# A change to a kernel

A Trainium2 kernel in Tile for eight cores. Each change is traced through the code before it is run; then its result is given, and at the end why.

## The inputs

From the reference program:

~~~python
D_MODEL = 1024
BATCH = 1
SEQ = 256
DEPTH = 2
CTX_LEN = 256
GRID_W = 64
N_HEADS = 8
QK_NOPE_DIM = 128
QK_ROPE_DIM = 64
V_HEAD_DIM = 128
Q_LORA_RANK = 256
KV_LORA_RANK = 256
ROPE_BASE = 10000.0
Q_BLOCK = 128
MLA_SCALE = (QK_NOPE_DIM + QK_ROPE_DIM) ** -0.5
MLA_WIDTH = N_HEADS * V_HEAD_DIM
S5_WIDTH = 1024
S5_GROUP = 16
S5_GROUPS = S5_WIDTH // S5_GROUP
S5_STATE = 64
DT_MIN = 1e-3
DT_MAX = 1e-1
D_FF = 2816
FFN_RESIDUAL_WEIGHT = 0.5
N_ADA = 9
EPS = 1e-6
IN_SPLITS = (Q_LORA_RANK, KV_LORA_RANK, QK_ROPE_DIM, S5_WIDTH, D_MODEL)
IN_COLS = Q_LORA_RANK + KV_LORA_RANK + QK_ROPE_DIM + S5_WIDTH + 2 * D_MODEL
kernel_name = "hybrid_mla_s5_macaron_dit"
~~~

The reference program's inputs, by name, type and shape, before any split over the cores:

~~~text
x: bfloat16 [1, 256, 1024]
c: bfloat16 [1, 1024]
ctx: bfloat16 [1, 256, 1024]
c_ctx: bfloat16 [1024]
ada_w: bfloat16 [2, 1024, 9216]
ada_b: bfloat16 [2, 9216]
norm_pre: bfloat16 [2, 3, 1024]
norm_post: bfloat16 [2, 3, 1024]
ffn_w_gate: bfloat16 [2, 2, 1024, 2816]
ffn_w_up: bfloat16 [2, 2, 1024, 2816]
ffn_w_down: bfloat16 [2, 2, 2816, 1024]
w_in: bfloat16 [2, 1024, 3648]
q_norm: bfloat16 [2, 256]
w_uq: bfloat16 [2, 256, 1536]
kv_norm: bfloat16 [2, 256]
w_ukv: bfloat16 [2, 256, 2048]
w_o_mla: bfloat16 [2, 1024, 1024]
s5_a_re: bfloat16 [2, 2, 64, 64]
s5_a_im: bfloat16 [2, 2, 64, 64]
s5_log_dt: bfloat16 [2, 2, 64]
s5_b_re: bfloat16 [2, 2, 64, 64, 16]
s5_b_im: bfloat16 [2, 2, 64, 64, 16]
s5_c_re: bfloat16 [2, 2, 64, 16, 64]
s5_c_im: bfloat16 [2, 2, 64, 16, 64]
s5_d: bfloat16 [2, 1024]
glu_w: bfloat16 [2, 1024, 1024]
glu_b: bfloat16 [2, 1024]
w_o_s5: bfloat16 [2, 1024, 1024]
w_out: bfloat16 [2, 1024, 1024]
~~~

## The kernel

This version passes the check below. Parts that the changes do not touch are left out, as marked.

~~~python
import math
import ml_dtypes
import numpy as np
import concourse.bass as bass
import concourse.tile as tile
from concourse import mybir
BF = mybir.dt.bfloat16
F32 = mybir.dt.float32
F16 = mybir.dt.float16
I32 = mybir.dt.int32
AF = mybir.ActivationFunctionType
OP = mybir.AluOpType
AX = mybir.AxisListType
PSUM = bass.MemoryType.PSUM
GROUPS = [list(range(8))]
ALL = ("core_a", "core_b", "hbm")
P = 128
DEPTH = 2
# ... lines 19 to 22 left out
T = 32
N = 256
NCH = 32
# ... lines 26 to 47 left out
def _tables():
# ... lines 49 to 59 left out
    ident = np.eye(128)
# ... lines 61 to 69 left out
def kernel(tc: tile.TileContext, ins: dict, outs: list) -> None:
    nc = tc.nc
    out = outs[0]
    V, S, G, PE, SY = nc.vector, nc.scalar, nc.gpsimd, nc.tensor, nc.sync
# ... lines 74 to 77 left out
    with es:
        cp = es.enter_context(tc.tile_pool(name="cst", bufs=1))
        wp = es.enter_context(tc.tile_pool(name="wts", bufs=1))
        fp = es.enter_context(tc.tile_pool(name="ffw", bufs=2))
        xp = es.enter_context(tc.tile_pool(name="xch", bufs=1))
        ap_ = es.enter_context(tc.tile_pool(name="act", bufs=1))
        s5p = es.enter_context(tc.tile_pool(name="s5w", bufs=1))
        pp = es.enter_context(tc.tile_pool(name="ps", bufs=6, space=PSUM))
        ps_ = es.enter_context(tc.tile_pool(name="pst", bufs=2, space=PSUM))
# ... lines 87 to 91 left out
        def sm_ps(name):
            return ps_.tile([P, 512], F32, name=name, tag="sm")
        cbf_h = const("cbf", np.concatenate([ident_np, np.ones((128, 128)), _eps_rows(bf)], 1).astype(bf))
        pid = SY.partition_id()
# ... lines 96 to 115 stand in the diff
        LDEP = mybir.DependencyInfo(mybir.DependencyClass.Sync, mybir.DependencyReason.DATA)
        def push(key, dst, src, us):
            LQ.append((key, dst, src, us))
        def pop(after=None):
            key, dst, src, us = LQ.pop(0)
            if dst is None:
                src()
                return 0.0
            ins_ = SY.dma_start(out=dst, in_=src)
            if after is not None:
                tc.add_manual_dep(ins_.ins, after.ins.name, LDEP, reason="load behind a send")
            return us
        def release(quota, after):
            while LQ and quota > 0.3:
                quota -= pop(after)
        def need(key):
            while any(e[0] == key for e in LQ):
                pop()
        adapair = wp.tile([P, 8, 1024], BF, name="adapair", tag="wout")
# ... lines 135 to 160 left out
        def load_mixer(l):
# ... lines 162 to 168 left out
            for i, base in enumerate((576, 1600, 2624)):
                for h in range(2):
                    push(key, w["ugg"][:, i, 4 * h:4 * h + 4], win[:, 4 * h:4 * h + 4, bass.ds(pid * 128 + base, 128)], 0.75)
            w["uq"] = wp.tile([P, 2, 256], BF, name="wuq", tag="wuq")
            push(key, w["uq"][:, :, 0:192], ins["w_uq"][l].rearrange("(k p) c -> p k c", p=P), 0.3)
            w["ukv"] = wp.tile([P, 2, 256], BF, name="wukv", tag="wukv")
            push(key, w["ukv"][:], ins["w_ukv"][l].rearrange("(k p) c -> p k c", p=P), 0.4)
            wk = wp.tile([P, 8, 256], BF, name="wk", tag="wk")
            src = w["lat"][:, :, 512:576]
            def derive():
                V.tensor_copy(wk[:, :, 0:128].rearrange("p k (h c) -> p k h c", h=2), src.unsqueeze(2).to_broadcast([P, 8, 2, 64]))
                sv = src.rearrange("p k (a b c) -> p k a b c", a=2, b=2)
                for h in range(2):
                    dv = wk[:, :, 128 + 64 * h:192 + 64 * h].rearrange("p k (a b c) -> p k a b c", a=2, b=2)
                    for b in range(2):
                        V.tensor_copy(dv[:, :, :, b], sv[:, :, :, 1 - b])
            def derive_q():
                sv = w["uq"][:, :, 128:192].rearrange("p k (a b c) -> p k a b c", a=2, b=2)
                dv = w["uq"][:, :, 192:256].rearrange("p k (a b c) -> p k a b c", a=2, b=2)
                for b in range(2):
                    V.tensor_copy(dv[:, :, :, b], sv[:, :, :, 1 - b])
# ... lines 190 to 207 stand in the diff
        ffw = {}
        ffw[0, 0] = load_ffn(0, 0)
        pop()
        pop()
        SY.dma_start(out=rowsA[48:120, :], in_=adb[0])
        SY.dma_start(out=rowsA[0:48, :], in_=ins["norm_pre"].rearrange("l s (k p) -> (l s k) p", p=P))
        need(("ffn", 0, 0))
        SY.dma_start(out=rowsD[0:16, :], in_=ins["s5_a_re"].rearrange("l d (q g) n -> (l d q) (g n)", g=2))
        SY.dma_start(out=rowsD[16:32, :], in_=ins["s5_a_im"].rearrange("l d (q g) n -> (l d q) (g n)", g=2))
        SY.dma_start(out=ldt[:], in_=ins["s5_log_dt"].rearrange("l d (q g) -> (l d q) g", g=2))
        SY.dma_start(out=rowsD[32:34, :], in_=ins["glu_b"][:])
        SY.dma_start(out=rowsD[34:36, :], in_=ins["s5_d"][:])
        def turned(src, n, name):
            t = cp.tile([P, n], F32, name=name)
            ps = ps_.tile([P, P], BF, name="tps", tag="sm")
            PE.transpose(ps[:, 0:n], src, ident[0:n, 0:n])
# ... lines 224 to 226 left out
        for s in ("c", "x"):
            X[s] = ap_.tile([P, 8, T], F32, name=f"X{s}", tag=f"X{s}", bufs=2)
# ... lines 229 to 233 left out
        def exchange(dst, src, stream, quota=1.6, **pat):
            with tc.collective(replica_groups=GROUPS, shared_outs=[dst], sems=1, stream=stream) as cc:
                (recv,) = cc.sems
                n = cc.remote_dma_broadcast_einops(dst, src, remote_sem=recv, **pat)
                trig = cc.last_trigger
                cc.wait_inc(recv, n, acquire=[dst])
# ... lines 240 to 243 left out
        def mod_send(l, sub):
            need(("ada", l, sub))
            w = adaw[l, sub]
            mps = sm_ps("mps")
            mv = mps[:, 0:6].rearrange("p (i v) -> p i v", v=2)
            for i in range(3):
                for k in range(8):
                    PE.matmul(mv[:, i], w[:, k, 128 * i:128 * i + 128], silc[:, k], start=(k == 0), stop=(k == 7))
            msend = ap_.tile([P, 3, 2], F32, name="msend", tag="msend")
            V.tensor_scalar(msend[:], mv, 0.5, None, OP.mult)
            mrecv = cp.tile([P, 24, 2], F32, name=f"mrecv{l}{sub}")
            exchange(mrecv[:].rearrange("p (r i) v -> p r (i v)", r=8), msend[:].rearrange("p i v -> p (i v)"), "mod", 0,
                     repeat="R p f -> S p R f")
            return mrecv
        def mod_use(l, sub, mrecv, which=("c", "x")):
            bias = adab[l][:, 24 * sub:24 * sub + 24]
            mt = mrecv[:].rearrange("p (m k) v -> p m k v", m=3)
            for s in which:
                if l == 1 and s == "c" and sub == 2:
                    continue
                vi = ("x", "c").index(s)
                md = cp.tile([P, 24], F32, name=f"M{l}{s}{sub}")
                V.tensor_tensor(md[:], mrecv[:, :, vi], bias, OP.add)
                A = cp.tile([P, 8], F32, name=f"A{l}{s}{sub}")
                V.scalar_tensor_tensor(A[:], md[:, 8:16], 1.0, npre8[:, l, sub], OP.add, OP.mult)
                mods[l, s, sub] = [A, md[:, 0:8], md[:, 16:24], None]
# ... lines 270 to 308 left out
        def enter(l, s, sub):
            A, B = mods[l, s, sub][0:2]
# ... lines 311 to 317 left out
            V.tensor_tensor(h[:], xa[:], bk(B), OP.add)
            H[s] = h
            HR[s] = gather_h(h, s)
        def tail(l, s, sub, make, e, nxt):
# ... lines 322 to 330 left out
            xn = ap_.tile([P, 8, T], F32, name=f"X{s}", tag=f"X{s}", bufs=2)
            V.tensor_tensor(xn[:], X[s][:], yg[:], OP.add)
            X[s] = xn
            if nxt is not None:
                yield from enter(nxt[0], s, nxt[1])
# ... lines 336 to 348 stand in the diff
            h = xp.tile([P, 8, T], F16, name="hs", tag="hs" + s)
            V.tensor_tensor(h[:], X[s][:], bt(rt[:]), OP.mult)
            HR[s] = gather_h(h, s)
        def modulate(s):
# ... lines 353 to 359 stand in the diff
            wg, wu, wd = ffw[l, f]
            act = ap_.tile([P, 3, N], BF, name="act", tag="act" + s)
            for m in range(3):
                mw = 128 if m < 2 else 96
                gu = mm_ps("gu")
                for i, wt in enumerate((wg, wu)):
                    for k in range(8):
                        mi = PE.matmul(gu[0:mw, 256 * i:256 * i + 256], wt[:, k, 128 * m:128 * m + mw], hr[:, :, k, :],
                                  start=(k == 0), stop=(k == 7))
                    if i == 0:
                        sg = ap_.tile([P, N], BF, name="sg", tag="sg", bufs=2)
                        S.activation(sg[0:mw], gu[0:mw, 0:256], AF.Silu)
                        fill(0.9)
# ... lines 373 to 375 left out
                fill(0.9)
                yield
            need(("ffd", l, f))
            snd = xp.tile([P, 8, 8, T], BF, name="snd", tag="snd" + s)
            for m2 in range(4):
                dps = mm_ps("dps")
                for j in range(2):
                    dm = 2 * m2 + j
                    for k in range(3):
                        kw = 128 if k < 2 else 96
                        PE.matmul(dps[:, 256 * j:256 * j + 256], wd[0:kw, k, 128 * dm:128 * dm + 128], act[0:kw, k],
                                  start=(k == 0), stop=(k == 2))
                dst = snd[:, :, 2 * m2:2 * m2 + 2, :].rearrange("p s m t -> p m s t")
                src = dps[:].rearrange("p (m s t) -> p m s t", m=2, s=8)
                if m2 < 3:
                    (V.tensor_copy if m2 == 1 else S.copy)(dst, src)
                    fill(0.5)
                    yield
                else:
                    V.tensor_copy(dst[:, 0], src[:, 0])
                    S.copy(dst[:, 1], src[:, 1])
# ... lines 397 to 399 left out
        def summed(s):
            def make():
                yps = sm_ps("yps")
                for r in range(8):
# ... lines 404 to 420 stand in the diff
        def s5_load(l):
            b = s5p.tile([P, 2, 8, 16], BF, name="s5b", tag=f"s5b{l}")
            c = s5p.tile([P, 2, 2, 64], BF, name="s5c", tag=f"s5c{l}")
            for i, nm in enumerate(("re", "im")):
# ... lines 425 to 436 stand in the diff
            ki = s5p.tile([P, 512], I32, name="ki", tag="s5q4")
            kf = s5p.tile([P, 512], F32, name="kf", tag="s5q5")
            a2 = s5p.tile([P, 512], F32, name="ang2", tag="s5q3")
            c = 0.25 + w / 1900
            V.tensor_scalar(ki[:, 0:w], ang, 1.0 / (2 * math.pi), None, OP.mult)
# ... lines 442 to 444 left out
            V.scalar_tensor_tensor(ang, kf[:, 0:w], -2 * math.pi, ang, OP.mult, OP.add)
# ... lines 446 to 449 left out
            V.tensor_scalar(a2[:, 0:w], ang, 1.5707, -2 * math.pi, OP.is_gt, OP.mult)
            yield c
            V.scalar_tensor_tensor(a2[:, 0:w], ang, math.pi / 2, a2[:, 0:w], OP.add, OP.add)
            S.activation(dst_c, a2[:, 0:w], AF.Sin)
            yield 2 * c
        f72 = lambda t: t.rearrange("p a b -> p (a b)")
# ... lines 456 to 461 stand in the diff
        ldtT = s5p.tile([P, 16], F32, name="ldtT")
        def s5_first():
            late["D"] = turned(rowsD[:], 36, "colD")
            are, aim = late["D"][:, 0:16], late["D"][:, 16:32]
            ldt2 = s5p.tile([16, 2, 64], BF, name="ldt2", tag="s5q3")
            V.tensor_copy(ldt2[:], ldt[:].unsqueeze(2).to_broadcast([16, 2, 64]))
            tps3 = ps_.tile([P, 16], BF, name="tps3", tag="sm")
            PE.transpose(tps3[:], ldt2[:].rearrange("p g n -> p (g n)"), ident[0:16, 0:16])
            V.tensor_copy(ldtT[:], tps3[:])
            dt, r, th, t1 = [sm[:, i] for i in range(4)]
# ... lines 472 to 474 left out
            rt = s5p.tile([P, 9, 16], F32, name="s5rt", tag="s5q3")
            tb = taus[:, 0:9].unsqueeze(2).to_broadcast([P, 9, 16])
            V.tensor_tensor(rt[:], r.unsqueeze(1).to_broadcast([P, 9, 16]), tb, OP.mult)
# ... lines 478 to 483 stand in the diff
            yield from sincos(f72(pw[:, 1]), f72(pw[:, 0]), f72(at[:]), 144)
            V.tensor_scalar(t2, t1, -1.0, 1.0, OP.mult, OP.add)
            V.reciprocal(t3, t2)
            V.scalar_tensor_tensor(em1, t1, 2.0, t3, OP.mult, OP.mult)
            V.tensor_scalar(er, em1, 1.0, None, OP.add)
            yield 0.9
            S.activation(s2, at[:, 1], AF.Sin, scale=0.5)
            V.tensor_tensor(t2, are, are, OP.mult)
            V.tensor_tensor(t3, aim, aim, OP.mult)
            V.tensor_tensor(t2, t2, t3, OP.add)
            V.reciprocal(den, t2)
            yield 0.9
            V.tensor_tensor(t1, s2, s2, OP.mult)
            V.scalar_tensor_tensor(t1, t1, -2.0, er, OP.mult, OP.mult)
            V.tensor_tensor(nr, t1, em1, OP.add)
            V.tensor_tensor(ni, er, pw[:, 1, 1], OP.mult)
            yield 0.9
            V.tensor_tensor(t1, nr, are, OP.mult)
            V.tensor_tensor(t2, ni, aim, OP.mult)
            V.tensor_tensor(t1, t1, t2, OP.add)
            V.tensor_tensor(fr, t1, den, OP.mult)
            yield 0.9
            V.tensor_tensor(t1, ni, are, OP.mult)
            V.tensor_tensor(t2, nr, aim, OP.mult)
            V.tensor_tensor(t1, t1, t2, OP.subtract)
            V.tensor_tensor(fi, t1, den, OP.mult)
# ... lines 510 to 516 stand in the diff
                br, bi = [s5raw[l][0][:, i].rearrange("p a c -> p c a") for i in range(2)]
                frb = fr[:, 8 * l:8 * l + 8].unsqueeze(1).to_broadcast([P, 16, 8])
                fib = fi[:, 8 * l:8 * l + 8].unsqueeze(1).to_broadcast([P, 16, 8])
                o = slice(8 * l, 8 * l + 8)
                V.tensor_tensor(bt1[:], br, frb, OP.mult)
                V.tensor_tensor(bt2[:], bi, fib, OP.mult)
                V.tensor_tensor(Bd[:, 0, :, o], bt1[:], bt2[:], OP.subtract)
                yield 0.6
                V.tensor_tensor(bt1[:], br, fib, OP.mult)
# ... lines 526 to 537 stand in the diff
            yield 0.6
            rot = s5p.tile([P, 2, 8, 64], BF, name="s5rot", tag="s5rot")
            yield from sincos(f72(rot[:, 1]), f72(rot[:, 0]), f72(ph[:]), 512)
            rho = s5p.tile([P, 8, 32], F32, name="s5rho", tag="s5rho")
            V.tensor_copy(rho[:], mag[:, 8, 8 * l:8 * l + 8].unsqueeze(2).to_broadcast([P, 8, 32]))
# ... lines 543 to 609 stand in the diff
                        if h == 0:
                            S.copy(K0[o, d, o], kv[o, 0, o])
                            S.copy(Kb[o, d, 1:4, o], kv[o, 1:4, o])
                        else:
                            S.copy(Kb[o, d, 4:8, o], kv[o, :, o])
# ... lines 615 to 622 stand in the diff
        qrow = cp.tile([P, 1], F32, name="qrow")
        qtab_h = const("qtab", qt_np.astype(bf))
        ktab_h = const("ktab", np.stack([kc_np, ks_np], 1).astype(bf))
        qtab = cp.tile([P, N], BF, name="qtab")
        ktab = cp.tile([P, 2, T], BF, name="ktab")
        def late_consts():
            SY.dma_start(out=qmask[:], in_=qm_h[:])
            SY.dma_start(out=qrow[:], in_=qrow_h[:])
            SY.dma_start(out=qtab[:], in_=qtab_h[:])
            SY.dma_start(out=ktab[:], in_=ktab_h[:][:, :, bass.ds(pid * T, T)])
        def mixer(l):
# ... lines 634 to 641 left out
            u = ap_.tile([P, 2, N], BF, name="u", tag="u", bufs=1)
# ... lines 643 to 685 left out
            def inputs(s):
                si = segs.index(s)
                ups = mm_ps("ups")
                for k in range(8):
                    PE.matmul(ups[:, 0:N], w["ugg"][:, 0, k], hr[s][:, :, k, :], start=(k == 0), stop=(k == 7))
                S.copy(u[:, si], ups[:, 0:N])
                for q in range(4):
                    V.tensor_scalar(um[:, q, si], u[:, si], qmask[:, q:q + 1], None, OP.mult)
            def gates(s):
                gps = mm_ps("gps")
                for i in range(2):
                    for k in range(8):
                        mi = PE.matmul(gps[:, N * i:N * i + N], w["ugg"][:, 1 + i, k], hr[s][:, :, k, :], start=(k == 0), stop=(k == 7))
                release(1.2, mi)
                gt = ap_.tile([P, 2, N], BF, name="gt", tag="gt" + s, bufs=1)
                S.activation(gt[:].rearrange("p a n -> p (a n)"), gps[:], AF.Tanh, scale=0.5)
                gate[s] = gt
# ... lines 703 to 709 stand in the diff
                Win = s5w[l]["Win"]
                if i == 0:
                    st["b"] = mm_ps("bri")
                    st["bs"] = s5p.tile([P, 2, 8, NCH], BF, name="bs", tag="s5q3")
                si = segs.index(s)
                for d in range(2):
                    for q in range(4):
                        c0 = 256 * i + NCH * (4 * d + q)
                        for j in range(8):
                            uv = um[:, q, si].rearrange("p (k j) -> p k j", j=8)[:, :, j]
                            if d == 1:
                                uv = uv[:, ::-1]
                            mi = PE.matmul(st["b"][:, c0:c0 + NCH], Win[:, d, i, j], uv, start=(j == 0), stop=(j == 7))
                release(1.2, mi)
                S.copy(st["bs"][:, i].rearrange("p a k -> p (a k)"), st["b"][:, 256 * i:256 * i + 256])
            def scan(s):
                sw = s5w[l]
# ... lines 727 to 742 stand in the diff
                yield
                if s == "x":
                    for i, xx in enumerate((x1, x2)):
                        cr = ap_.tile([P, 8], F32, name="carry", tag=f"carry{i}")
                        V.tensor_tensor(cr[:], rho[:, :, 1], z[:, 0, i, :, NCH - 1], OP.mult)
                        yield
                        V.tensor_tensor(xx[:, :, 0], xx[:, :, 0], cr[:], OP.add)
# ... lines 750 to 752 left out
                for i, xx in enumerate((x1, x2)):
                    V.tensor_tensor_scan(fl(z[:, si, i]), fl(rho[:]), fl(xx[:]), 0.0, OP.mult, OP.add)
                    yield
                j0 = NCH - 1 if last and s == "c" else 0
                n = NCH - j0 if s == "c" else NCH - 1
                k0 = kk.start + j0
                cs = rot[:, :, :, k0:k0 + n]
                b4 = [P, 2, 8, n]
                p12, p34 = r12[:, :, :, 0:n], r34[:, :, :, 0:n]
                V.tensor_tensor(p12, z[:, si, 0, :, j0:j0 + n].unsqueeze(1).to_broadcast(b4), cs, OP.mult)
                yield
                V.tensor_tensor(p34, z[:, si, 1, :, j0:j0 + n].unsqueeze(1).to_broadcast(b4), cs[:, ::-1], OP.mult)
                yield
                V.tensor_tensor(so[:, 0, :, k0 + 1:k0 + 1 + n], p12[:, 0], p34[:, 0], OP.subtract)
                yield
# ... lines 768 to 774 stand in the diff
                uv = u[:, si].rearrange("p (k j) -> p k j", j=8)
                PE.matmul(yps[:, 0:N], Kb[:, 0, 0], u[:, si], start=True, stop=False, **mmk)
                for d in range(2):
                    for tau in range(1, 8):
                        if d == 0:
                            PE.matmul(yv[:, :, tau:8], Kb[:, 0, tau], uv[:, :, 0:8 - tau], start=False, stop=False, **mmk)
                        else:
                            mi = PE.matmul(yv[:, :, 0:8 - tau], Kb[:, 1, tau], uv[:, :, tau:8], start=False, stop=False, **mmk)
# ... lines 783 to 789 stand in the diff
                    for i in range(2):
                        for d in range(2):
                            sv = so[:, i, 4 * d + q, cols(s)]
                            if d == 1:
                                sv = sv[:, ::-1]
# ... lines 795 to 801 stand in the diff
                g1 = ap_.tile([P, N], F32, name="g1", tag="g1")
                S.activation(g1[:], yv1, AF.Square)
                V.tensor_scalar(g1[:], g1[:], 0.044715, 1.0, OP.mult, OP.add)
                V.tensor_tensor(g1[:], g1[:], yv1, OP.mult)
                S.activation(g1[:], g1[:], AF.Tanh, scale=0.7978845608028654)
                zt = xp.tile([P, N], BF, name="zt", tag="zt" + s)
                V.scalar_tensor_tensor(zt[:], g1[:], 1.0, yv1, OP.add, OP.mult)
# ... lines 809 to 812 left out
            def keys(s):
                si = segs.index(s)
                kps = mm_ps("knp")
                for k in range(2):
                    PE.matmul(kps[:, 0:N], w["ukv"][:, k, 0:128], lat[s][:, 2 + k], start=(k == 0), stop=(k == 1))
                for c2 in range(2):
                    for k in range(2):
                        PE.matmul(kps[:, N + 128 * c2:N + 128 * c2 + 128], lat[s][:, 2 + k, 128 * c2:128 * c2 + 128], w["ukv"][:, k, 128:256],
# ... lines 821 to 823 left out
            def queries(s):
                if "dq" not in st:
                    w["derive_q"]()
                    st["dq"] = True
                qps = mm_ps("qps")
                for i in range(2):
                    for k in range(2):
                        PE.matmul(qps[:, N * i:N * i + N], w["uq"][:, k, 128 * i:128 * i + 128], lat[s][:, k], start=(k == 0), stop=(k == 1))
                qn = ap_.tile([P, 2, N], F16, name="qn", tag="qn", bufs=1)
                S.copy(qn[:, 0], qps[:, 0:N])
                if s == "x":
                    V.tensor_tensor(qn[:, 1], qps[:, N:2 * N], qtab[:], OP.mult)
                else:
                    V.tensor_scalar(qn[:, 1], qps[:, N:2 * N], qrow[:, 0:1], None, OP.mult)
                kq[s] = qn
# ... lines 839 to 858 left out
            def attend(s):
                nk = 2 if s == "c" else 4
                pT = ap_.tile([P, 4, N], BF, name="pT", tag="pT", bufs=1)
                for qc, (pe, dg) in enumerate(att[s]):
# ... lines 863 to 865 left out
                    dst = pT[:, 0:nk, 128 * qc:128 * qc + 128]
                    src = tp[:, 0:128 * nk].rearrange("p (c q) -> p c q", c=nk)
# ... lines 868 to 883 left out
            def glu(s):
# ... lines 885 to 897 left out
            def mla_out(s):
                yp = mm_ps("yp")
                for r in range(8):
                    PE.matmul(yp[:, 0:N], w["omla"][:, r], orc[s][:, r], start=(r == 0), stop=(r == 7))
                ya = ap_.tile([P, N], F32, name="ya", tag="ya" + s)
                V.scalar_tensor_tensor(ya[:], gate[s][:, 0], 1.0, yp[:, 0:N], OP.add, OP.mult)
                st["ya", s] = ya
            def s5_out(s):
                yp = mm_ps("yp2")
                for r in range(8):
                    PE.matmul(yp[:, 0:N], w["os5"][:, r], zzr[s][:, r], start=(r == 0), stop=(r == 7))
                yb = ap_.tile([P, N], F32, name="yb", tag="g1")
                V.scalar_tensor_tensor(yb[:], gate[s][:, 1], 1.0, yp[:, 0:N], OP.add, OP.mult)
                ysn = xp.tile([P, 8, T], BF, name="ysn", tag="ysn" + s)
                V.scalar_tensor_tensor(ysn[:].rearrange("p s t -> p (s t)"), yb[:], 0.25, st["ya", s][:], OP.mult, OP.add)
                yr = xp.tile([P, 8, T], BF, name="yr", tag="yr" + s)
                exchange(yr[:], ysn[:], "s" + s, rearrange="R p S t -> S p R t")
# ... lines 915 to 920 stand in the diff
                            PE.matmul(wps[:, T * mo:T * mo + T], w["out"][:, r, 128 * mo:128 * mo + 128], yrc[s][:, r], start=(r == 0), stop=(r == 7))
                    return wps[:, 0:256]
                return make
# ... lines 924 to 929 left out
        def weave(pattern, **gens):
            for ch in pattern:
                next(gens[ch], None)
            run(*gens.values())
        ENG = mybir.EngineType
        with tc.manual_schedule(engines={ENG.PE, ENG.Activation, ENG.DVE}):
            colC = turned(rowsC[:], 16, "colC")
            silt = cp.tile([P, 16], F32, name="silt")
            S.activation(silt[:], colC[:], AF.Tanh, scale=0.5)
            silc = cp.tile([P, 8, 2], BF, name="silc")
# ... lines 940 to 942 left out
            for k in range(8):
                PE.transpose(xps[:, k], xin[:, 128 * k:128 * k + 128], ident[0:64, 0:64])
# ... lines 945 to 947 left out
            mr00 = mod_send(0, 0)
# ... lines 949 to 953 left out
            need(("ffd", 0, 0))
            SY.dma_start(out=rowsB[0:72, :], in_=adb[1])
            SY.dma_start(out=rowsB[72:120, :], in_=ins["norm_post"].rearrange("l s (k p) -> (l s k) p", p=P))
            SY.dma_start(out=rowsB[120:124, :], in_=ins["q_norm"].rearrange("l (i p) -> (l i) p", p=P))
            SY.dma_start(out=rowsB[124:128, :], in_=ins["kv_norm"].rearrange("l (i p) -> (l i) p", p=P))
            s5raw = {l: s5_load(l) for l in range(DEPTH)}
            adaw[0, 1] = load_ada(0, 1)
            need(("ada", 0, 1))
            late_consts()
# ... lines 963 to 970 stand in the diff
            colB = turned(rowsB[:], P, "colB")
            adab[1] = colB[:, 0:72]
# ... lines 973 to 976 left out
            next(kx)
            mr01 = mod_send(0, 1)
            next(kx)
            next(kx)
            tc_ = tail(0, "c", 0, summed("c"), 0, (0, 1))
            next(tc_)
            next(kx)
            mod_use(0, 1, mr01)
            next(tc_)
            next(kx)
            next(kx)
            next(kx)
            next(tc_, None)
# ... lines 990 to 997 stand in the diff
            m.inputs("c")
            tx = tail(0, "x", 0, summed("x"), 0, (0, 1))
            next(tx)
            m.states("c", 0)
            next(tx)
            m.states("c", 1)
# ... lines 1004 to 1016 stand in the diff
            m.attend("c")
            sx = m.scan("x")
# ... lines 1019 to 1022 left out
            m.queries("x")
            m.intra("x")
            m.glu("c")
# ... lines 1026 to 1029 left out
            m.s5_out("c")
# ... lines 1031 to 1033 left out
            next(tc_)
            m.glu("x")
            next(tc_)
            m.mla_out("x")
            run(tc_)
# ... lines 1039 to 1045 stand in the diff
            next(kc)
# ... lines 1047 to 1053 stand in the diff
            weave("kkktktkkktkk", k=core(1, 0, "c"), t=tail(0, "x", 2, summed("x"), 0, (1, 0)))
            mod_use(1, 1, mr11)
            weave("kkktktkkktkk", k=core(1, 0, "x"), t=tail(1, "c", 0, summed("c"), 0, (1, 1)))
            mr12 = mod_send(1, 2)
            mod_use(1, 2, mr12, ("x",))
# ... lines 1059 to 1063 left out
            next(tx)
            m.states("c", 0)
            next(tx)
# ... lines 1067 to 1096 left out
        of = xp.tile([P, 8, 256], BF, name="of", tag="hrc")
# ... lines 1098 to 1100 left out
~~~

## The check

Each version is built for the chip and then run in the instruction-level simulator with its race detector on. The run must end, and the outputs must be finite and agree with the reference within bounds. A version can fail by a data race, a semaphore race, a deadlock, NaN or inf, wrong values, a read of memory that it has not written, or a refusal by the build. The simulator fills memory that was never written with NaN and refuses most reads of bytes that still belong to an earlier tile. Tile gives a tile its slot at its first write; tiles of one tag take their slots in the order in which the code first writes them, while other ready work may be reordered; a deadlock over slots is found when the kernel is built.

## Change 1, to the kernel above

~~~diff
--- before.py
+++ after.py
@@ -96,20 +96,28 @@
         warm = cp.tile([P, 1], F32, name="warm")
         V.memset(warm[:], 0.0)
         S.activation(warm[:], warm[:], AF.Tanh)
+        CA = s5p.tile([P, 2, 9, 2, 16, 8], BF, name="s5CA")
+        PT = s5p.tile([P, 8, 2, 16, 8], BF, name="s5PT")
+        Bm = s5p.tile([P, 2, 8, 2, 16], BF, name="s5Bm")
+        Kb = s5p.tile([P, 2, 8, P], BF, name="s5Kb")
+        G.memset(CA[:], 0.0)
+        V.memset(PT[:], 0.0)
+        V.memset(Bm[:], 0.0)
+        V.memset(Kb[:], 0.0)
         rowsA = cp.tile([P, P], BF, name="rowsA")
         rowsB = cp.tile([P, P], BF, name="rowsB")
         rowsC = cp.tile([16, P], BF, name="rowsC")
         rowsD = cp.tile([36, P], BF, name="rowsD")
         V.memset(rowsA[:], 0.0)
+        cbf = cp.tile([P, 352], BF, name="cbf")
+        S.dma_start(out=cbf[:], in_=cbf_h[:])
         S.dma_start(out=rowsC[0:8, :], in_=ins["c"].rearrange("o (k p) -> (o k) p", p=P))
         S.dma_start(out=rowsC[8:16, :], in_=ins["c_ctx"].rearrange("(k p) -> k p", p=P))
-        cbf = cp.tile([P, 352], BF, name="cbf")
-        S.dma_start(out=cbf[:], in_=cbf_h[:])
         ident, ones = cbf[:, 0:128], cbf[:, 128:256]
         epst = cbf[:, 256:352].rearrange("p (e t) -> p e t", e=3)
         xin = xp.tile([2 * T, 1024], BF, name="xin", tag="os")
-        S.dma_start(out=xin[0:T, :], in_=ins["ctx"][0])
-        S.dma_start(out=xin[T:2 * T, :], in_=ins["x"][0])
+        SY.dma_start(out=xin[0:T, :], in_=ins["ctx"][0])
+        SY.dma_start(out=xin[T:2 * T, :], in_=ins["x"][0])
         adb = ins["ada_b"].rearrange("l (i p) -> l i p", p=P)
         ldt = cp.tile([16, 2], BF, name="ldt")
         LQ = []
@@ -190,18 +198,19 @@
             w["derive"], w["derive_q"] = derive, derive_q
             w["wk"] = wk
             return w
-        def load_mixer2(l):
+        def load_mixer2(l, part):
             w = mixw[l]
-            key2 = ("mix2", l)
-            for nm, src_ in (("omla", "w_o_mla"), ("glu", "glu_w"), ("os5", "w_o_s5")):
-                w[nm] = wp.tile([P, 8, 128], BF, name="w" + nm, tag="w" + nm)
-                v = ins[src_][l].rearrange("(k p) c -> p k c", p=P)
-                for h in range(2):
-                    push(key2, w[nm][:, 4 * h:4 * h + 4], v[:, 4 * h:4 * h + 4], 0.75)
-            w["out"] = wp.tile([P, 8, 1024], BF, name="wout", tag="wout")
-            v = ins["w_out"][l].rearrange("(k p) c -> p k c", p=P)
-            for k in range(8):
-                push(key2, w["out"][:, k], v[:, k], 0.8)
+            if part == 0:
+                for nm, src_ in (("omla", "w_o_mla"), ("glu", "glu_w"), ("os5", "w_o_s5")):
+                    w[nm] = wp.tile([P, 8, 128], BF, name="w" + nm, tag="w" + nm)
+                    v = ins[src_][l].rearrange("(k p) c -> p k c", p=P)
+                    for h in range(2):
+                        push(("mix2", l), w[nm][:, 4 * h:4 * h + 4], v[:, 4 * h:4 * h + 4], 0.75)
+            else:
+                w["out"] = wp.tile([P, 8, 1024], BF, name="wout", tag="wout")
+                v = ins["w_out"][l].rearrange("(k p) c -> p k c", p=P)
+                for k in range(8):
+                    push(("out", l), w["out"][:, k], v[:, k], 0.8)
         adaw = {}
         adaw[0, 0] = load_ada(0, 0)
         need(("ada", 0, 0))
@@ -336,13 +345,14 @@
         FQ = []
         def fill(us):
             while FQ and us > 0:
-                c = next(FQ[0], None)
+                c = next(FQ[0][1], None)
                 if c is None:
                     FQ.pop(0)
                 else:
                     us -= c
-        def drain_fill():
-            fill(1e9)
+        def drain(name):
+            while any(e[0] == name for e in FQ):
+                fill(0.01)
         late = {}
         def start(s):
             rt = norm_in(s)
@@ -353,7 +363,10 @@
             A, B = mods[0, s, 0][0:2]
             for k in range(8):
                 hk = HR[s][:, :, k, :]
-                V.tensor_scalar(hk, hk, A[:, k:k + 1], B[:, k:k + 1], OP.mult, OP.add)
+                if k % 2 == 0:
+                    V.tensor_scalar(hk, hk, A[:, k:k + 1], B[:, k:k + 1], OP.mult, OP.add)
+                else:
+                    S.activation(hk, hk, AF.Identity, bias=B[:, k:k + 1], scale=A[:, k:k + 1])
         def core(l, f, s):
             need(("ffn", l, f))
             hr = HR[s]
@@ -404,17 +417,6 @@
                     PE.matmul(yps[:, 0:256], ident, RC[s][:, r], start=(r == 0), stop=(r == 7))
                 return yps[:, 0:256]
             return make
-        FQ = []
-        def fill(us):
-            while FQ and us > 0:
-                c = next(FQ[0], None)
-                if c is None:
-                    FQ.pop(0)
-                else:
-                    us -= c
-        def drain_fill():
-            fill(1e9)
-        late = {}
         mixw = {}
         s5w = {}
         E = V
@@ -425,12 +427,6 @@
                 SY.dma_start(out=b[:, i], in_=ins["s5_b_" + nm][l].rearrange("d (q g) n c -> (g n) (d q) c", g=2))
                 SY.dma_start(out=c[:, i], in_=ins["s5_c_" + nm][l].rearrange("d g c n -> (g c) d n"))
             return b, c
-        CA = s5p.tile([P, 2, 2, 9, 4, 2, 16], BF, name="s5CA")
-        Bm = s5p.tile([P, 2, 2, 4, 2, 16], BF, name="s5Bm")
-        Kb = s5p.tile([P, 2, 8, P], BF, name="s5Kb")
-        G.memset(CA[:], 0.0)
-        G.memset(Bm[:], 0.0)
-        G.memset(Kb[:], 0.0)
         taus = s5p.tile([P, 64], F32, name="taus")
         G.iota(taus[:], pattern=[[1, 64]], base=0, channel_multiplier=0, allow_small_or_imprecise_dtypes=True)
         def sincos(dst_s, dst_c, ang, w):
@@ -456,6 +452,7 @@
         sm = s5p.tile([P, 16, 16], F32, name="s5sm")
         pw = s5p.tile([P, 2, 9, 16], F32, name="s5pw")
         pwb = s5p.tile([P, 2, 9, 16], BF, name="s5pwb")
+        pwr = s5p.tile([P, 2, 8, 2, 2, 4], BF, name="s5pwr")
         mag = s5p.tile([P, 9, 16], F32, name="s5mag")
         at = s5p.tile([P, 9, 16], F32, name="s5at")
         Bd = s5p.tile([P, 2, 16, 16], BF, name="s5B")
@@ -478,6 +475,7 @@
             V.tensor_tensor(at[:], th.unsqueeze(1).to_broadcast([P, 9, 16]), tb, OP.mult)
             S.activation(mag[:], rt[:], AF.Exp)
             S.activation(t1, r, AF.Tanh, scale=0.5)
+            S.activation(warm[:], warm[:], AF.Silu)
         def s5_early():
             are, aim = late["D"][:, 0:16], late["D"][:, 16:32]
             (dt, r, th, t1, t2, t3, em1, er, s2, nr, ni, den, fr, fi) = [sm[:, i] for i in range(14)]
@@ -510,7 +508,11 @@
             yield 0.9
             V.tensor_tensor(pwb[:, 0], pw[:, 0], mag[:], OP.mult)
             V.tensor_tensor(pwb[:, 1], pw[:, 1], mag[:], OP.mult)
-            yield 0.4
+            for d in range(2):
+                src = pwb[:, :, 0:8].rearrange("p i t (l d q) -> p i t l d q", l=2, d=2)[:, :, :, :, d]
+                for i in range(2):
+                    V.tensor_copy(pwr[:, i, :, :, d], src[:, i, ::-1] if d == 0 else src[:, i])
+            yield 1.0
             bt1 = s5p.tile([P, 16, 8], F32, name="s5bt1", tag="s5q4")
             bt2 = s5p.tile([P, 16, 8], F32, name="s5bt2", tag="s5q5")
             for l in range(DEPTH):
@@ -526,12 +528,35 @@
                 V.tensor_tensor(bt2[:], bi, frb, OP.mult)
                 V.tensor_tensor(Bd[:, 1, :, o], bt1[:], bt2[:], OP.add)
                 yield 0.6
-        def s5_params(l):
-            c = s5raw[l][1]
+        def s5_in(l):
+            w = s5w[l]
+            Win = w["Win"] = s5p.tile([P, 2, 2, 8, P], BF, name="s5Win", tag="s5Win")
+            lo = slice(8 * l, 8 * l + 8)
+            b4 = [P, 4, 16, 8]
+            for i in range(2):
+                for jh in range(2):
+                    js = slice(4 * jh, 4 * jh + 4)
+                    pr, pi = [pwr[:, a, js, l].rearrange("p t d q -> p t (d q)").unsqueeze(2).to_broadcast(b4) for a in range(2)]
+                    bR, bI = [Bd[:, a, :, lo].unsqueeze(1).to_broadcast(b4) for a in range(2)]
+                    e1 = s5p.tile([P, 5, 16, 8], BF, name="s5e1", tag="s5e1")
+                    e2 = s5p.tile([P, 5, 16, 8], BF, name="s5e2", tag="s5e2")
+                    V.tensor_tensor(e1[:, 0:4], pr, bR if i == 0 else bI, OP.mult)
+                    V.tensor_tensor(e2[:, 0:4], pi, bI if i == 0 else bR, OP.mult)
+                    yield 0.7
+                    for h in range(2):
+                        o = slice(64 * h, 64 * h + 64)
+                        V.tensor_tensor(PT[o, js, h], e1[o, 0:4], e2[o, 0:4], OP.subtract if i == 0 else OP.add)
+                    yield 9.0
+                    for d in range(2):
+                        wps = ps_.tile([P, 4, P], F32, name="wps", tag="sm")
+                        for j4 in range(4):
+                            for q in range(4):
+                                PE.matmul(wps[32 * q:32 * q + 32, j4], PT[:, 4 * jh + j4, :, :, 4 * d + q].rearrange("p g c -> p (g c)"),
+                                          ident, start=True, stop=True, tile_position=(0, 32 * q), skip_group_check=True)
+                        (V.tensor_copy if d else S.copy)(Win[:, d, i, js], wps[:])
+                    yield 0.5
+        def s5_rot(l):
             w = s5w[l] = {}
-            Win = s5p.tile([P, 2, 2, 8, P], BF, name="s5Win", tag="s5Win")
-            PT = s5p.tile([P, 2, 8, 4, 2, 16], BF, name="s5PT", tag="s5PT")
-            G.memset(PT[:], 0.0)
             ph = s5p.tile([P, 8, 64], F32, name="s5ph", tag="s5ph")
             V.tensor_tensor(ph[:], at[:, 8, 8 * l:8 * l + 8].unsqueeze(2).to_broadcast([P, 8, 64]),
                             taus[:].unsqueeze(1).to_broadcast([P, 8, 64]), OP.mult)
@@ -543,67 +568,51 @@
             V.memset(rho[:, :, 0:1], 0.0)
             w["rot"], w["rho"] = rot, rho
             yield 0.4
-            cdup = s5p.tile([P, 2, 2, 2, 64], BF, name="s5cd", tag="s5q4")
+        def s5_out(l):
+            c = s5raw[l][1]
+            lo = slice(8 * l, 8 * l + 8)
+            cdup = s5p.tile([P, 2, 2, 2, 64], BF, name="s5cd", tag="s5cd")
             V.tensor_copy(cdup[:], c[:].unsqueeze(3).to_broadcast([P, 2, 2, 2, 64]))
-            CT = s5p.tile([P, 2, 2, 16, 4], BF, name="s5CT", tag="s5CT")
-            for d in range(2):
-                for i in range(2):
-                    cps = ps_.tile([P, P], BF, name="cps", tag="sm")
-                    PE.transpose(cps[:], cdup[:, i, d].rearrange("p u n -> p (u n)"), ident)
-                    cv = cps[:].rearrange("p (q g c) -> p q g c", q=4, g=2)
-                    S.copy(CT[0:64, i, d].rearrange("p c q -> p q c"), cv[0:64, :, 0])
-                    S.copy(CT[64:128, i, d].rearrange("p c q -> p q c"), cv[64:128, :, 1])
-                yield 0.3
-            def scatter(dst, src, scale):
+            for h in range(2):
+                o = slice(64 * h, 64 * h + 64)
+                V.tensor_copy(Bm[o, :, :, h], Bd[o, :, :, lo].rearrange("p i c a -> p i a c"))
+            CT = s5p.tile([P, 2, 16, 8], BF, name="s5CT", tag="s5CT")
+            yield 9.0
+            cps = ps_.tile([P, 2, 2, P], BF, name="cps", tag="sm")
+            for i in range(2):
+                for d in range(2):
+                    PE.transpose(cps[:, i, d], cdup[:, i, d].rearrange("p u n -> p (u n)"), ident)
+            for i in range(2):
+                cv = cps[:, i].rearrange("p d (q g c) -> p (d q) g c", q=4, g=2)
                 for h in range(2):
                     o = slice(64 * h, 64 * h + 64)
-                    S.activation(dst[o, :, :, h], src[o].rearrange("p t c q -> p t q c"), AF.Copy, scale=scale)
-            for d in range(2):
-                lo = 8 * l + 4 * d
-                pr = pwb[:, 0, :, lo:lo + 4].unsqueeze(2).to_broadcast([P, 9, 16, 4])
-                pi = pwb[:, 1, :, lo:lo + 4].unsqueeze(2).to_broadcast([P, 9, 16, 4])
-                cr = CT[:, 0, d].unsqueeze(1).to_broadcast([P, 9, 16, 4])
-                ci = CT[:, 1, d].unsqueeze(1).to_broadcast([P, 9, 16, 4])
-                bR, bI = Bd[:, 0, :, lo:lo + 4], Bd[:, 1, :, lo:lo + 4]
-                for h in range(2):
-                    S.copy(Bm[64 * h:64 * h + 64, d, 0, :, h], bR[64 * h:64 * h + 64].rearrange("p c q -> p q c"))
-                    S.copy(Bm[64 * h:64 * h + 64, d, 1, :, h], bI[64 * h:64 * h + 64].rearrange("p c q -> p q c"))
-                prj, pij = pwb[:, 0, 0:8, lo:lo + 4], pwb[:, 1, 0:8, lo:lo + 4]
-                if d == 0:
-                    prj, pij = prj[:, ::-1], pij[:, ::-1]
-                prj = prj.unsqueeze(2).to_broadcast([P, 8, 16, 4])
-                pij = pij.unsqueeze(2).to_broadcast([P, 8, 16, 4])
-                bRb = bR.unsqueeze(1).to_broadcast([P, 8, 16, 4])
-                bIb = bI.unsqueeze(1).to_broadcast([P, 8, 16, 4])
-                for n, dst, x0, y0, x1, y1, op, sc in (
-                        (9, CA[:, d, 0], pr, cr, pi, ci, OP.subtract, 1.0),
-                        (9, CA[:, d, 1], pr, ci, pi, cr, OP.add, -1.0),
-                        (8, PT[:, 0], prj, bRb, pij, bIb, OP.subtract, 1.0),
-                        (8, PT[:, 1], prj, bIb, pij, bRb, OP.add, 1.0)):
-                    e1 = s5p.tile([P, 9, 16, 4], BF, name="s5e1", tag="s5e1", bufs=2)
-                    e2 = s5p.tile([P, 9, 16, 4], BF, name="s5e2", tag="s5e2")
-                    V.tensor_tensor(e1[:, 0:n], x0, y0, OP.mult)
-                    yield 0.4
-                    V.tensor_tensor(e2[:, 0:n], x1, y1, OP.mult)
-                    yield 0.5
-                    V.tensor_tensor(e1[:, 0:n], e1[:, 0:n], e2[:, 0:n], op)
-                    scatter(dst, e1[:, 0:n], sc)
-                    yield 0.4
-                for i in range(2):
-                    for jh in range(2):
-                        wps = ps_.tile([P, 4, P], BF, name="wps", tag="sm")
-                        for j4 in range(4):
-                            PE.transpose(wps[:, j4], PT[:, i, 4 * jh + j4].rearrange("p q g c -> p (q g c)"), ident)
-                        V.tensor_copy(Win[:, d, i, 4 * jh:4 * jh + 4], wps[:])
-                        yield 0.4
-            K0 = s5p.tile([P, 2, P], BF, name="s5K0", tag="s5e1", bufs=2)
+                    S.activation(CT[o, i].rearrange("p c a -> p a c"), cv[o, :, h], AF.Copy, scale=1.0 - 2.0 * i)
+            yield 0.3
+            for i in range(2):
+                for t0, n in ((0, 4), (4, 5)):
+                    ts = slice(t0, t0 + n)
+                    b4 = [P, n, 16, 8]
+                    pr, pi = [pwb[:, a, ts, lo].unsqueeze(2).to_broadcast(b4) for a in range(2)]
+                    cr, ci = [CT[:, a].unsqueeze(1).to_broadcast(b4) for a in range(2)]
+                    e1 = s5p.tile([P, 5, 16, 8], BF, name="s5e1", tag="s5e1")
+                    e2 = s5p.tile([P, 5, 16, 8], BF, name="s5e2", tag="s5e2")
+                    V.tensor_tensor(e1[:, 0:n], pr, cr if i == 0 else ci, OP.mult)
+                    V.tensor_tensor(e2[:, 0:n], pi, ci if i == 0 else cr, OP.mult)
+                    yield 0.8
+                    for h in range(2):
+                        o = slice(64 * h, 64 * h + 64)
+                        V.tensor_tensor(CA[o, i, ts, h], e1[o, 0:n], e2[o, 0:n], OP.add if i == 0 else OP.subtract)
+                    yield 0.8
+            yield 9.0
+            K0 = s5p.tile([P, 2, P], BF, name="s5K0", tag="s5K0")
             V.memset(K0[:], 0.0)
             for d in range(2):
+                dq = slice(4 * d, 4 * d + 4)
                 for h in range(2):
                     kps = sm_ps("kps")
                     for i in range(2):
-                        PE.matmul(kps[:], Bm[:, d, i].rearrange("p q g c -> p (q g c)"),
-                                  CA[:, d, i, 4 * h:4 * h + 4].rearrange("p a q g c -> p (a q g c)"), start=(i == 0), stop=(i == 1))
+                        PE.matmul(kps[:], Bm[:, i, dq].rearrange("p q g c -> p (q g c)"),
+                                  CA[:, i, 4 * h:4 * h + 4, :, :, dq].rearrange("p a g c q -> p a q (g c)"), start=(i == 0), stop=(i == 1))
                     kv = kps[:].rearrange("p (a m) -> p a m", a=4)
                     for q in range(4):
                         o = slice(32 * q, 32 * q + 32)
@@ -615,8 +624,9 @@
                     yield 0.2
             V.tensor_tensor(K0[:, 0], K0[:, 0], K0[:, 1], OP.add)
             V.scalar_tensor_tensor(Kb[:, 0, 0], ident, late["D"][:, 34 + l:35 + l], K0[:, 0], OP.mult, OP.add)
-            w["CA"], w["Win"], w["Kb"] = CA, Win, Kb
             yield 0.4
+        def s5_all(l):
+            return [(("rot", l), s5_rot(l)), (("in", l), s5_in(l)), (("out", l), s5_out(l))]
         qmask = cp.tile([P, 4], F32, name="qmask")
         qm_h = const("qm", (np.arange(128)[:, None] // 32 == np.arange(4)[None, :]).astype(np.float32))
         qrow_h = const("qrow", (np.arange(128)[:, None] < 64).astype(np.float32))
@@ -703,7 +713,7 @@
             cols = lambda s: slice(NCH * segs.index(s), NCH * segs.index(s) + NCH)
             def states(s, i):
                 if "b" not in st:
-                    drain_fill()
+                    drain(("in", l))
                     st["z"] = s5p.tile([P, 2, 2, 8, NCH], BF, name="z12", tag="s5ph")
                     st["so"] = s5p.tile([P, 2, 8, 64], BF, name="so", tag="so")
                     G.memset(st["so"][:, :, :, 0:1], 0.0)
@@ -727,16 +737,15 @@
                 rot, rho = sw["rot"], sw["rho"]
                 z, so, bs = st["z"], st["so"], st["bs"]
                 kk = cols(s)
-                r12 = s5p.tile([P, 2, 8, NCH], BF, name="r12", tag="s5q4")
-                r34 = s5p.tile([P, 2, 8, NCH], BF, name="r34", tag="s5q5")
+                t1, t2 = [s5p.tile([P, 512], F32, name=nm, tag=tg) for nm, tg in (("t1", "s5q4"), ("t2", "s5q5"))]
+                r12, r34 = [t[:, 0:256].bitcast(BF).rearrange("p (i a k) -> p i a k", i=2, a=8) for t in (t1, t2)]
                 cs = rot[:, :, :, kk]
                 b4 = [P, 2, 8, NCH]
                 V.tensor_tensor(r12[:], bs[:, 0].unsqueeze(1).to_broadcast(b4), cs, OP.mult)
                 yield
                 V.tensor_tensor(r34[:], bs[:, 1].unsqueeze(1).to_broadcast(b4), cs[:, ::-1], OP.mult)
                 yield
-                x1 = s5p.tile([P, 8, NCH], F32, name="x1", tag="s5e1", bufs=2)
-                x2 = s5p.tile([P, 8, NCH], F32, name="x2", tag="s5e2")
+                x1, x2 = [t[:, 256:512].rearrange("p (a k) -> p a k", a=8) for t in (t1, t2)]
                 V.tensor_tensor(x1[:], r12[:, 0], r34[:, 0], OP.add)
                 yield
                 V.tensor_tensor(x2[:], r34[:, 1], r12[:, 1], OP.subtract)
@@ -768,7 +777,7 @@
                 V.tensor_tensor(so[:, 1, :, k0 + 1:k0 + 1 + n], p12[:, 1], p34[:, 1], OP.add)
             mmk = dict(skip_group_check=True)
             def intra(s):
-                Kb = s5w[l]["Kb"]
+                drain(("out", l))
                 si = segs.index(s)
                 yps = mm_ps("s5y")
                 yv = yps[:, 0:N].rearrange("p (k j) -> p k j", j=8)
@@ -783,7 +792,6 @@
                 release(1.2, mi)
                 st["yps", s] = yps
             def readout(s):
-                CA = s5w[l]["CA"]
                 so, yps = st["so"], st["yps", s]
                 yv = yps[:, 0:N].rearrange("p (k j) -> p k j", j=8)
                 for q in range(4):
@@ -795,7 +803,7 @@
                             for t in range(8):
                                 tau = t + 1 if d == 0 else 8 - t
                                 PE.matmul(yv[32 * q:32 * q + 32, :, t],
-                                          CA[:, d, i, tau, q].rearrange("p g c -> p (g c)"), sv, start=False,
+                                          CA[:, i, tau, :, :, 4 * d + q].rearrange("p g c -> p (g c)"), sv, start=False,
                                           stop=(d == 1 and i == 1 and t == 7), tile_position=(0, 32 * q), **mmk)
             def gelu(s):
                 yv1 = st["yps", s][:, 0:N]
@@ -915,6 +923,7 @@
                 yrc[s] = yr
             def mixed(s):
                 def make():
+                    need(("out", l))
                     wps = sm_ps("wops")
                     for mo in range(8):
                         for r in range(8):
@@ -963,8 +972,8 @@
             mixw[0] = load_mixer(0)
             release(3.6, None)
             adaw[0, 2] = load_ada(0, 2)
-            FQ += [s5_early(), s5_params(0)]
-            fill(2.0)
+            FQ += [("early", s5_early())] + s5_all(0)
+            fill(1.0)
             mod_use(0, 0, mr00)
             modulate("c")
             run(core(0, 0, "c"))
@@ -990,8 +999,7 @@
             m = mixer(0)
             run(tc_, kx)
             m.latents("c")
-            mr02 = mod_send(0, 2)
-            load_mixer2(0)
+            load_mixer2(0, 0)
             ffw[0, 1] = load_ffn(0, 1)
             adaw[1, 0] = load_ada(1, 0)
             fill(3.0)
@@ -1004,13 +1012,15 @@
             m.keys("c")
             weave("ssxssssssss", s=m.scan("c"), x=tx)
             m.gates("c")
+            mr02 = mod_send(0, 2)
+            load_mixer2(0, 1)
+            m.queries("c")
             m.intra("c")
-            m.queries("c")
-            mod_use(0, 2, mr02)
             m.latents("x")
             m.scores("c")
             m.readout("c")
             m.gelu("c")
+            mod_use(0, 2, mr02)
             m.inputs("x")
             m.states("x", 0)
             m.states("x", 1)
@@ -1039,7 +1049,7 @@
             mr10 = mod_send(1, 0)
             adaw[1, 1] = load_ada(1, 1)
             ffw[1, 0] = load_ffn(1, 0)
-            FQ.append(s5_params(1))
+            FQ += s5_all(1)
             kc = core(0, 1, "c")
             m.s5_out("x")
             next(kc)
@@ -1047,7 +1057,8 @@
             weave("tktktkkkkkk", k=kc, t=tail(0, "x", 1, m.mixed("x"), 1, (0, 2)))
             mod_use(1, 0, mr10)
             mixw[1] = load_mixer(1)
-            load_mixer2(1)
+            load_mixer2(1, 0)
+            load_mixer2(1, 1)
             weave("kkktktkkktkk", k=core(0, 1, "x"), t=tail(0, "c", 2, summed("c"), 0, (1, 0)))
             mr11 = mod_send(1, 1)
             adaw[1, 2] = load_ada(1, 2)
~~~

### Trace

1. The diff in order.
- Setup: `CA`, `PT`, `Bm` in new layouts, and `Kb`, zeroed at the start (V, except CA on G). The `cbf` DMA moves ahead of `rowsC`; `xin` loads move to SY.
- `load_mixer2(l, part)`: `w["out"]` (tag `wout`) gets its own key `("out", l)`.
- `fill`/`drain`: FQ holds (name, generator) pairs; a duplicate definition goes.
- `modulate`: odd k on ScalarE.
- New tile `pwr`; a Silu on `warm`.
- `s5_params` splits into `s5_rot`, `s5_in`, `s5_out`; tags `s5cd`, `s5K0`, `s5e1`, `s5e2`; PSUM tag `sm`.
- `states`, `intra`, `scan`, `readout`: drains by name; x1/x2 become halves of the `s5q4`/`s5q5` tiles.
- Main sequence: `mod_send(0, 2)`, `mod_use(0, 2, ..)`, `queries("c")` move; FQ is fed by `s5_all`.

2. Setup. CA has 2·9·2·16·8 = 4608 elements, as before; Bm has 512 and Kb is unchanged. PT has 2048, as the old tagged PT. The zeros matter: CA, PT and Bm are later written only where h matches the partition half. Nothing writes the other half, in either layer, so one memset serves both. `xin` is written whole by two DMAs of 32 partitions (T = 32, tile 64 rows). Closed.

3. Space. The old e1/e2 took 2·1152 + 1152 = 3456 B. The new ones take 2·1280 = 2560, plus cd 1024, K0 512 and pwr 512, which is 4608. Growth is 1152 B and CT is 512 B both times. Small; the total cannot be formed.

4. Does `FQ[0][1]` always meet a pair? Every printed feed is one: `[("early", s5_early())] + s5_all(0)` and `s5_all(1)`. `drain(("in", 0))` calls fill(0.01) until that entry is popped, and early and rot sit before it, so they finish too. A yield of 9.0 only ends one fill call. `s5_in` runs `w = s5w[l]` at its first next(), after `s5_rot` set it. The mixer's own `s5_out(s)` is local to mixer, so `s5_all` gets the outer one.

5. pwr. `src` is [P, i, t, l, q] for fixed d; `pwr[:, i, :, :, d]` is [P, 8, 2, 4], and `src[:, i, ::-1]` is the same shape with t reversed. The old code reversed t for d = 0 only. Column index 8l+4d+q matches the old `lo = 8 * l + 4 * d`. Agrees.

6. `s5_in`. For l = 0, i = 0, jh = 0: pr is [P,4,8] broadcast over 16, bR is [P,16,8] broadcast over 4, e1 is [P,4,16,8]. The write `PT[o, js, h]` is [64,4,16,8]. Signs: i = 0 gives pr·bR − pi·bI; i = 1 gives pr·bI + pi·bR; both are the old ones. Both SBUF inputs start at the same partition, 0 or 64, so the two-quadrant hang does not arise.
 PT is now one buffer for both i. The matmuls of i = 0 read `PT[:, 4 * jh + j4, ...]`; the i = 1 writes to those bytes come later in code, and Tile tracks that WAR. Last trip i = 1, jh = 1 likewise.

7. The new matmul in place of a transpose. lhsT `PT[:, j, :, :, 4d+q]` is [P,2,16] with strides 128 and 8, which merges to 32 columns of stride 8. The moving operand is ident, 128 columns; the output `wps[32q:32q+32, j4]` is 32 partitions × 128 fp32. Row (g c) inside quadrant q gives the old (q g c) row order. `wps` is F32 [P,4,128] = 2048 B, one bank.
 Does `start=True` in one bank hurt? The Trainium skill's PSUM page says first_mm clears bits, not data, over bank × quadrant; every matmul is a one-shot group, so no sum is lost. All use row tile 0 with different column tiles, and that page lets column tiles share a bank. Each evacuation follows its tile's sixteen matmuls, and d = 0 and d = 1 are separate tiles.

8. `s5_out`. cps is BF [P,2,2,128] = 1024 B, with transposes at even, contiguous runs. `cv` merges d and q (strides 128 and 32) into 8; `cv[o, :, h]` is [64,8,16], matched by CT's rearrange. CT's four writes cover both halves and both i before V reads it.
 Sign: the scale is −1 for i = 1, so ci' = −ci. CA[0] = pr·cr + pi·ci' = pr·cr − pi·ci. CA[1] = pr·ci' − pi·cr = −(pr·ci + pi·cr). Both equal the old values. Taus split as 0..3 and 4..8, all nine, n = 5 fitting e1.

9. K matmul. The moving `CA[:, i, 4h:4h+4, :, :, dq]` viewed as p a q (g c) has free dims 4, 4, 32 with strides 256, 1, 8: 512 elements in the old (a q g c) order. Three free dims fit a 4-D operand. Bm's lhsT is contiguous, 128. K0 is zeroed before its diagonal blocks are copied. Readout's `CA[:, i, tau, :, :, 4 * d + q]` is again 32 columns of stride 8.

10. Does the looser drain let a filler take a slot that scan still needs? `states` drains only "in", so `s5_out` may be left in FQ while scan runs. It takes slots of `s5cd`, `s5CT`, `s5e1`, `s5e2`, `s5K0` and PSUM `sm`; scan holds `s5q3`, `s5q4`, `s5q5`, `s5ph`, `so`, `s5rot`, `s5rho` and its carry tiles. The sets do not meet, because cdup left `s5q4` and x1/x2 left the e tags. `s5_rot(1)` does use q3..q5 and `s5ph`, but `FQ += s5_all(1)` comes after `m.glu("x")` and `m.mla_out("x")` of layer 0. Its ("in",1) drain precedes layer 1's own `bs`, since FQ is in order.

11. scan's views. t1 is 512 F32; the first 256 words viewed as BF give 512 elements = 2·8·32, and words 256..511 are x1 as 8·32. The r and x regions are disjoint bytes, and every read of x or r follows a write in this scan. Slots of 2048 B equal ki/kf. `fl(xx[:])` merges the contiguous half.

12. Are CA and Kb ready at first read? `intra` calls `drain(("out", l))` before its first Kb matmul, and readout("c") follows intra("c"). Layer 1's CA writes come later than layer 0's reads in code; Tile orders the WAR.

13. modulate. ScalarE computes func(scale·in + bias) with [P,1] pointers; A and `md[:, 0:8]` are F32 SBUF and hk is F16 SBUF, so the operands are legal. The in-place address is identical, and k slices are disjoint between V and S. Closed.

14. Loads. `mod_send(0, 2)` now follows `load_ada(1, 0)`. Do the two share a slot so that the new load blocks? The allocation in load_ada is left out. What is printed: `adapair` and `wout` share tag `wout`, and `load_mixer2(0, 1)` comes after `mod_send(0, 2)`, so the out DMAs are traced behind any adapair read there. `mixed` calls `need(("out", l))` before reading `w["out"]`. `need` in mod_send pops until no ("ada",0,2) entry is left in the queue. No cycle is visible.

15. `mod_use(0, 2, mr02)` stays after the send and before `m.s5_out("c")`; its consumer is a sub-2 enter in a tail of `m.mixed`. The exchange's receive wait covers mrecv. The order is the same on all cores.

16. Silu on `warm` reads bytes already written; the table switch is the compiler's.

17. Weighing: nothing fails on the printed lines. The riskiest new access is scan's packing of r and x into `s5q4`/`s5q5` beside an undrained `s5_out`; it closes on cdup's `tag="s5cd"` and on `drain(("in", l))`. The residue is the unseen load_ada slots. The forecast is a pass.

Verdict before the run: it passes the check (chance of passing: 83 in 100).

### Result

The version passed the check.

## Why change 1 passed

A near version deadlocked:

~~~text
concourse.bass_interp.DeadlockException: Deadlock detected!
Tile so_3596 (needed by I-3597, InstMemset from kernel.py::719) is waiting for a slot of tag 'so' (without tag= or offset=, a tile's tag is its name) of pool 's5w' (bufs=1); all of that tag's slots are held by so_1043.
Tile ang2_1009 (needed by I-1216, InstTensorScalarPtr from kernel.py::446) is waiting for a slot of tag 's5q3' of pool 's5w' (bufs=1); all of that tag's slots are held by bs_1046.
If the tiles on a line above must be live at the same time, raise bufs= for their tag or give some of them another tag.
[cut]
~~~

From that version to this one:

~~~diff
--- before.py
+++ after.py
@@ -530,5 +530,5 @@
                 yield 0.6
         def s5_in(l):
-            w = s5w[l] = {}
+            w = s5w[l]
             Win = w["Win"] = s5p.tile([P, 2, 2, 8, P], BF, name="s5Win", tag="s5Win")
             lo = slice(8 * l, 8 * l + 8)
@@ -557,5 +557,5 @@
                     yield 0.5
         def s5_rot(l):
-            w = s5w[l]
+            w = s5w[l] = {}
             ph = s5p.tile([P, 8, 64], F32, name="s5ph", tag="s5ph")
             V.tensor_tensor(ph[:], at[:, 8, 8 * l:8 * l + 8].unsqueeze(2).to_broadcast([P, 8, 64]),
@@ -572,5 +572,5 @@
             c = s5raw[l][1]
             lo = slice(8 * l, 8 * l + 8)
-            cdup = s5p.tile([P, 2, 2, 2, 64], BF, name="s5cd", tag="s5q4")
+            cdup = s5p.tile([P, 2, 2, 2, 64], BF, name="s5cd", tag="s5cd")
             V.tensor_copy(cdup[:], c[:].unsqueeze(3).to_broadcast([P, 2, 2, 2, 64]))
             for h in range(2):
@@ -627,5 +627,5 @@
             yield 0.4
         def s5_all(l):
-            return [(("in", l), s5_in(l)), (("rot", l), s5_rot(l)), (("out", l), s5_out(l))]
+            return [(("rot", l), s5_rot(l)), (("in", l), s5_in(l)), (("out", l), s5_out(l))]
         qmask = cp.tile([P, 4], F32, name="qmask")
         qm_h = const("qm", (np.arange(128)[:, None] // 32 == np.arange(4)[None, :]).astype(np.float32))
@@ -734,11 +734,10 @@
                 S.copy(st["bs"][:, i].rearrange("p a k -> p (a k)"), st["b"][:, 256 * i:256 * i + 256])
             def scan(s):
-                drain(("rot", l))
                 sw = s5w[l]
                 rot, rho = sw["rot"], sw["rho"]
                 z, so, bs = st["z"], st["so"], st["bs"]
                 kk = cols(s)
-                r12 = s5p.tile([P, 2, 8, NCH], BF, name="r12", tag="s5q4")
-                r34 = s5p.tile([P, 2, 8, NCH], BF, name="r34", tag="s5q5")
+                t1, t2 = [s5p.tile([P, 512], F32, name=nm, tag=tg) for nm, tg in (("t1", "s5q4"), ("t2", "s5q5"))]
+                r12, r34 = [t[:, 0:256].bitcast(BF).rearrange("p (i a k) -> p i a k", i=2, a=8) for t in (t1, t2)]
                 cs = rot[:, :, :, kk]
                 b4 = [P, 2, 8, NCH]
@@ -747,6 +746,5 @@
                 V.tensor_tensor(r34[:], bs[:, 1].unsqueeze(1).to_broadcast(b4), cs[:, ::-1], OP.mult)
                 yield
-                x1 = s5p.tile([P, 8, NCH], F32, name="x1", tag="s5e1")
-                x2 = s5p.tile([P, 8, NCH], F32, name="x2", tag="s5e2")
+                x1, x2 = [t[:, 256:512].rearrange("p (a k) -> p a k", a=8) for t in (t1, t2)]
                 V.tensor_tensor(x1[:], r12[:, 0], r34[:, 0], OP.add)
                 yield
~~~

The easiest break is slot `s5q3`, shared by `bs` of `states` and `ang2` of `sincos`. `a2 = s5p.tile(...)` is called at the start of `sincos`, but its first write follows later, and the rule printed in the check says a slot is taken at the first write.

The near version listed `("in", l)` before `("rot", l)`. `drain(("in", l))` could therefore return with the rot filler unfinished. `S.copy(st["bs"]...)` then took `s5q3`, and the message shows `ang2_1009` waiting for `bs_1046`. `bs` is freed only after scan reads it, but scan first ran `drain(("rot", l))` and needs `rot`, which needs `ang2`. That is a cycle. The wait of `so_3596` for `so_1043` is likely a consequence: layer 0 never finishes with its `so`.

Here `s5_all` returns rot, then in, then out. `fill` works from `FQ[0]`, so `drain(("in", l))` finishes `s5_rot`, and every `ang2` write, before `bs` exists. For layer 1 `FQ += s5_all(1)` comes after layer 0's scans.

Only `s5_out` may be left unfinished, and it no longer meets scan: `cdup` has tag `s5cd`, and `x1`, `x2` are halves of the `s5q4` and `s5q5` tiles. Those two changes without the reordering: not run.

On a chip. No chip run of this version is shown, and a pass in the simulator leaves that open.

The trace in hindsight. The forecast was right. Step 4 decided it: "early and rot sit before it, so they finish too". Step 10 added the layer 1 case and the separation of `s5_out` from scan. The 4608 B and 3456 B sums, the 16 matmuls per `wps` tile, the 512 moving columns and the signs of `CA` recount correctly. Step 17 ranks scan's packing into `s5q4`/`s5q5` beside an undrained `s5_out` as the riskiest access, while the near version's message names the `ang2` and `bs` pair. Step 13 rested on the left-out `gather_h` and step 14 on the left-out `load_ada` slots. The pass settles, for this build, that no slot cycle remains and that the space fits.

To carry over. When a full drain of queued fillers becomes a drain by name, check that every filler whose tiles share a tag with the code after the drain, where one tile still holds its slot when the other is first written, sits at or before that name in the queue, counting a tile's slot from its first write.
